# A change to a kernel

A Trainium2 kernel in raw Bass. Each change is traced through the code before it is run; then its result is given, and at the end why.

## The inputs

From the reference program:

~~~python
D_MODEL = 2048
BATCH = 1
SEQ = 256
DEPTH = 1
DEC_BATCH = 8
DEC_SEQ = 8
PAST_LEN = 256
PAGE_SIZE = 128
MIX_W = D_MODEL
NSA_W = MIX_W // 2
POOL_W = MIX_W - NSA_W
HEAD_DIM = 64
N_HEADS = NSA_W // HEAD_DIM
N_KV = 4
GROUP = N_HEADS // N_KV
KV_W = N_KV * HEAD_DIM
CMP_BLOCK = 32
CMP_STRIDE = 16
SEL_BLOCK = 64
SEL_TOP = 16
WINDOW = 512
Q_BLOCK = 64
POOL_SIZES = (2, 4, 8, 16)
N_POOL = len(POOL_SIZES)
POOL_GW = POOL_W // N_POOL
POOL_BUF = max(POOL_SIZES) - 1
PEER_HEADS = 8
PEER_QDIM = 256
N_KEYS = 128
N_EXPERTS = N_KEYS * N_KEYS
PEER_TOPK = 16
PEER_TBLOCK = 128
IN_COLS = NSA_W + 3 * 2 * KV_W + 3 * N_HEADS + POOL_W
EPS = 1e-6
NEG = -1e30
FORCE_BONUS = 1e4
kernel_name = 'hymba_nsa_pool_peer_step'
~~~

The reference program's inputs, by name, type and shape:

~~~text
x_prompt: float32 [1, 256, 2048]
x_sample: float32 [8, 8, 2048]
cache_kv_cmp: float32 [20, 128, 2, 4, 64]
cache_kv_slc: float32 [20, 128, 2, 4, 64]
cache_kv_win: float32 [8, 256, 2, 4, 64]
state_pool: float32 [8, 15, 1024]
page_table: int32 [8, 2]
c_prompt: float32 [1, 2048]
c_sample: float32 [8, 2048]
w_ada: float32 [2048, 12288]
b_ada: float32 [12288]
g_norm1: float32 [2048]
g_norm2: float32 [2048]
w_in: float32 [2048, 3632]
w_out: float32 [2048, 2048]
g_qnorm: float32 [64]
g_knorm: float32 [3, 64]
cmp_pe: float32 [2, 32, 4, 64]
w_cmp: float32 [2, 4, 32, 64, 64]
w_pool: float32 [4, 256, 256]
pool_scale: float32 [1024]
peer_wq: float32 [2048, 2048]
peer_subkeys: float32 [2, 8, 128, 128]
peer_u: float32 [16384, 2048]
peer_v: float32 [16384, 2048]
~~~

## The kernel

This version passes the check below. Parts that the changes do not touch are left out, as marked.

~~~python
import numpy as np
import concourse.bass as bass
from concourse import mybir
from contextlib import ExitStack
F32 = mybir.dt.float32
I32 = mybir.dt.int32
U32 = mybir.dt.uint32
ALU = mybir.AluOpType
ACT = mybir.ActivationFunctionType
X_AXIS = mybir.AxisListType.X
D = 2048
NK = D // 128
TP = 256
DB, DT = 8, 8
TS = DB * DT
TOK = TP + TS
TILES = 3
PAST, PAGE = 256, 128
HD, NKV, GROUP = 64, 4, 4
NH = NKV * GROUP
NSA_W = NH * HD
KVW = NKV * HD
POOL_W = D - NSA_W
POOL_SIZES = (2, 4, 8, 16)
POOL_GW = POOL_W // 4
POOL_BUF = 15
CMP_BLOCK, CMP_STRIDE = 32, 16
NC_ = (TP - CMP_BLOCK) // CMP_STRIDE + 1
NS_C = DB * NC_
NSEQ = DB + 2
IN_COLS = NSA_W + 6 * KVW + 3 * NH + POOL_W
COL_C, COL_S, COL_W = NSA_W, NSA_W + 2 * KVW, NSA_W + 4 * KVW
COL_GL = NSA_W + 6 * KVW
COL_U = COL_GL + 3 * NH
PH, PK, TOPK = 8, 128, 16
HP = 2 * PH
EPS = 1e-6
SC_QK = HD ** -0.5
MASKED = -1e30
NSLOT = 8
N_LOW, NSLOT_LOW = 10, 5
N_PHYS = (DB * (PAST // PAGE) * 5) // 4
WORDS = 53208
NROW = 6
GROUPS = [[0], [1, 2]]
KV_PAUSE, OUT_PAUSE, WQ_PAUSE = 2, 7, 12
LOOP_ROW0 = 2 * 128 - NROW
SECTION = 512
KP = 4
C_ID, C_BLK, C_SELF, C_SELT, C_FOLD, C_IOTA, C_VALID, C_PAGE, C_ROW9 = 0, 128, 256, 280, 536, 600, 616, 618, 619
C_N = 620
def constants():
    c = np.zeros((128, C_N), np.float32)
    p = np.arange(128)
    c[p, C_ID + p] = 1.0
    c[:, C_BLK:C_BLK + 128] = (p[:, None] // 64 == p[None, :] // 64) / 64.0
# ... lines 57 to 62 left out
            c[32 * j + (m % TS) // DT, C_SELT + 128 + m] = 1.0
    c[DB + 1, C_SELT:C_SELT + 256] = 1.0
    c[p, C_FOLD + p % 64] = 1.0
    c[:, C_IOTA:C_IOTA + 16] = np.arange(16)
    c[:, C_VALID] = p >= CMP_BLOCK - 1
    c[:, C_VALID + 1] = 1.0
    c[:, C_PAGE] = p
    c[DB + 1, C_ROW9] = 1.0
    slopes = (2.0 ** (-8.0 * np.arange(1, NH + 1) / NH)).astype(np.float32)
    inv = 1.0 / SC_QK
    q, k = np.arange(128), np.arange(256)
    dist = (128 + q[:, None] - k[None, :])
    bias = np.where(dist[:, None] >= 0, -inv * slopes[None, :, None] * dist[:, None], MASKED)
# ... lines 76 to 117 left out
def build(nc, I, O, scratch):
    ctx = ExitStack()
    with ctx:
        arena = ctx.enter_context(nc.sbuf_tensor("arena", [128, WORDS], F32))
        PS = ctx.enter_context(nc.psum_tensor("PS", [128, 8, 512], F32))
        def sem(name):
            return ctx.enter_context(nc.semaphore(name))
        def view(at, *dims):
            n = int(np.prod(dims))
            v = arena[:, at:at + n]
            if len(dims) == 1:
                return v
            names = "abcde"[:len(dims)]
            return v.rearrange(f"p ({' '.join(names)}) -> p {' '.join(names)}",
                               **{k: d for k, d in zip(names[1:], dims[1:])})
        R_MOD, R_RING, R_H, R_Z, R_P = 0, 12288, 28672, 34816, 45816
# ... lines 134 to 136 left out
        Z = view(R_Z, TILES, IN_COLS)
        X = view(R_Z, TILES, D)
        at = [R_P]
        def keep(*dims):
            v = view(at[0], *dims)
            at[0] += int(np.prod(dims))
            return v
        cst = keep(C_N)
# ... lines 145 to 167 left out
        KC = keep(2, 9 * NC_)
        VCp = keep(256)
        stat = keep(40)
        b1T = stat[:, 0:2 * NK]
        qkr = keep(3, 24)
        mxv, nm, sm = keep(2, 4), keep(2, 4), keep(2, 4)
        gates_s = keep(DB, 3)
        pgf = keep(16)
        pgi = keep(16).bitcast(I32)
        pgx = keep(16).bitcast(I32)
        vg_at = at[0]
        VK = keep(TILES, 2, KVW)
        GK = keep(TILES, 3 * NH)
        biasC = keep(2, 16, NC_)
        PC = keep(2, 16, NC_)
        biasCS = view(vg_at + TILES * (2 * KVW + 3 * NH), DB, NS_C)
# ... lines 184 to 192 left out
        QT = view(R_MOD, 8, TP)
        QTs = view(R_MOD + 8 * TP, 2, DB, 4 * DT)
        KT = view(R_MOD + 8 * TOK, 2, 2, TOK)
        VCs = view(R_MOD + 8 * TOK + 4 * TOK, 256)
        CT = view(R_RING, 4, NSEQ, 256)
        WC = [view(R_RING + 10240, 2, CMP_BLOCK, HD), view(R_H, 2, CMP_BLOCK, HD)]
        cpage = view(R_RING + 14336, 4, 512)
        sq_z = view(R_H + 4096, 24, HD)
        VCT = view(R_H + 4096, 2, 9 * NC_)
# ... lines 202 to 204 left out
        past_u = view(R_RING + 10240, POOL_W)
        WP = view(R_RING + 11264, 4, 2, POOL_GW)
        DTt = view(R_RING + 5120, 8, TOK)
        g2b = view(R_RING + 7680, D)
        OT = view(R_H, NK, 3 * 128)
        biasP = view(R_Z, NH, 256)
        Pp = view(R_Z + 4096, 2, 2, 512)
        PTp = view(R_Z + 6144, 2, 1280)
        biasS = view(R_Z, DB, PAST + TS)
        kpage = [view(o, 2, 2, KVW) for o in (R_Z + 2560, R_Z + 3584, R_Z + 9968)]
        vpage = [view(o, 2, 2, KVW) for o in (R_MOD, R_MOD + 1024)]
        KTb = view(R_Z + 4608, 2, 2, 2, 256)
        Ps = view(R_Z + 6656, 2, 760)
# ... lines 218 to 231 left out
        def x1(t):
            return X1_0 if t == 0 else X1_12[:, t - 1]
        def h2(t):
            return H2_0 if t == 0 else H2_12[:, t - 1]
        def scratch_of(group):
            base = R_RING if group == 0 else R_Z
            n = len(GROUPS[group])
            sc = view(base, n, HP, PK)
            o = base + n * 2048
            k = o + 4096
            return dict(sc=sc, cand=view(o, PH, TOPK, TOPK), onehot=view(o + 2048, PH, TOPK, TOPK),
                        val1=view(k, HP, TOPK), idx1=view(k + 256, HP, TOPK).bitcast(U32), idx1f=view(k + 512, HP, TOPK),
                        val2=view(k + 768, PH, TOPK), idx2=view(k + 896, PH, TOPK).bitcast(U32), ab_i=view(k + 1024, 2, PH, TOPK).bitcast(U32),
                        ab_f=view(k + 1280, 2, PH, TOPK), picked=view(k + 1536, 2, PH, TOPK))
        s_cst, s_cin, s_x, s_sk, s_gain = sem("consts_in"), sem("cond_in"), sem("x_in"), sem("subkeys_in"), sem("gains_in")
        s_piece = [sem(f"piece_in{i}") for i in range(NSLOT)]
        s_piece2 = [sem(f"second_piece_in{i}") for i in range(4)]
        s_free = sem("piece_used")
        s_sig, s_cps, s_cT = sem("cond_exp"), sem("cond_T_psum"), sem("cond_T_ready")
        s_adaC, s_bada = sem("ada_copied"), sem("bias_ada_in")
        s_sq, s_ms, s_rt, s_rs, s_xn = sem("squares"), sem("mean_sq"), sem("root"), sem("rstd"), sem("x_normed")
        s_gT, s_gTc = sem("gain_T_psum"), sem("gain_T")
        s_m1, s_m1c = sem("mod1_psum"), sem("mod1_ready")
        s_xt, s_hA, s_hD = sem("x_T_psum"), sem("h_prompt_ready"), sem("h_sample_ready")
        s_zA, s_zD = sem("z_tiles12_ready"), sem("z_tile0_ready")
        s_gexp, s_zms, s_zrt, s_norm = sem("gate_exp"), sem("z_mean_sq"), sem("z_root"), sem("qk_normed")
        s_wc, s_pe, s_ctz, s_pt_in, s_pgx = sem("w_cmp_in"), sem("cmp_pe_in"), sem("cmp_zeroed"), sem("page_table_in"), sem("page_rows")
        s_cpage = [sem(f"cmp_page_in{i}") for i in range(4)]
        s_ct, s_ctc, s_cmp = sem("cmp_T_psum"), sem("cmp_T"), sem("cmp_psum")
        s_kc1, s_kcm, s_kc2, s_kc3, s_kc = sem("kc_squares"), sem("kc_mean"), sem("kc_meaned"), sem("kc_root"), sem("kc_ready")
        s_vct, s_vcp, s_vc = sem("vc_T"), sem("vc_psum"), sem("vc_ready")
        s_qt, s_qtA, s_qtD = sem("qk_T_psum"), sem("q_T"), sem("k_T")
        s_plin, s_dp, s_dt, s_yp, s_yo = sem("pool_in"), sem("pool_d_psum"), sem("pool_d"), sem("pool_y_psum"), sem("pool_y")
        s_bp, s_bc, s_bs = sem("bias_prompt_in"), sem("bias_cmp_in"), sem("bias_sample_in")
        s_csc, s_cmx, s_cex, s_pc = sem("cmp_scores"), sem("cmp_shifted"), sem("cmp_exp"), sem("cmp_probs")
        s_S, s_mx, s_exp, s_pn = sem("scores"), sem("row_max"), sem("exps"), sem("probs")
        s_T, s_TA, s_TD, s_o, s_oc = sem("probs_T_psum"), sem("probs_T_a"), sem("probs_T_d"), sem("out_psum"), sem("out_ready")
        s_kpage = [sem(f"key_pages_in{i}") for i in range(3)]
        s_vpage = [sem(f"value_pages_in{i}") for i in range(2)]
        s_a2 = sem("scale2_with_gain")
# ... lines 272 to 276 left out
        s_zout = sem("z_outputs_stored")
# ... lines 278 to 294 left out
        def link(ins):
            n_link[0] += 1
            ins.then_inc(dve_chain, 1)
            nc.vector.wait_ge(dve_chain, n_link[0])
        def wait(eng, s, n):
            if n > 0:
                eng.wait_ge(s, n)
        ADA_N = 6 * D // SECTION
        ADA_FIRST = 8
# ... lines 304 to 308 left out
        IN_SEC = [0, 512, COL_C, COL_S, COL_W, COL_U, COL_U + 512]
        NIN = len(IN_SEC)
        ADA_WITH = [3, 3] + [2] * 5
        pieces = [("ada", s, p) for s in range(ADA_FIRST) for p in range(4)]
# ... lines 313 to 320 left out
        n_early = len(pieces)
        for group in range(2):
            pieces += [("out", n, p, group) for n in range(4) for p in range(4)]
            pieces += [("wq", n, p, group) for n in range(4) for p in range(4)]
        n_first = n_early + 32
        index = {p: i for i, p in enumerate(pieces)}
        slot_no = [i % NSLOT if i < n_early - N_LOW else (i - n_early + N_LOW) % NSLOT_LOW if i < n_early
                   else (i - n_early) % 4 if i < n_first else NSLOT + (i - n_first) % 4 for i in range(len(pieces))]
        count, arrived, former, last_in = [0] * (NSLOT + 4), [], [], [-1] * (NSLOT + 4)
        for i, p in enumerate(pieces):
            k = slot_no[i]
            count[k] += 32 if p[0] == "out" and p[2] < 2 else 16
            arrived.append(count[k])
            former.append(last_in[k])
# ... lines 335 to 337 left out
        def slot(i):
            k = slot_no[i]
            return (ring[:, k], s_piece[k]) if k < NSLOT else (ring2[:, k - NSLOT], s_piece2[k - NSLOT])
        def used(eng, kind, n, p=3, *group):
            eng.wait_ge(s_free, index[(kind, n, p, *group)] + 1)
        gl_w = view(R_RING + slot_no[index[("gl", 0, 0)]] * KP * SECTION, NK, 48)
        def load_piece(eng, i):
            kind, n, p = pieces[i][:3]
            dst, done = slot(i)
            wait(eng, s_free, former[i] + 1)
            cols = slice(n * SECTION, (n + 1) * SECTION)
            if kind == "ada":
                eng.dma_start(dst, w_ada_v[:, KP * p:KP * p + KP, cols]).then_inc(done, 16)
            elif kind == "in":
                eng.dma_start(dst, w_in_v[:, KP * p:KP * p + KP, IN_SEC[n]:IN_SEC[n] + SECTION]).then_inc(done, 16)
            elif kind == "wq":
                eng.dma_start(dst, w_wq_v[:, KP * p:KP * p + KP, cols]).then_inc(done, 16)
            elif kind == "gl":
                eng.dma_start(gl_w, w_in_v[:, :, COL_GL:COL_GL + 48]).then_inc(done, 16)
            elif p < 2:
                for gi in range(2):
                    eng.dma_start(dst[64 * gi:64 * gi + 64], w_out_nsa[p, gi, :, :, cols]).then_inc(done, 16)
            else:
                eng.dma_start(dst, w_out_pool[:, KP * (p - 2):KP * (p - 2) + KP, cols]).then_inc(done, 16)
        CBLK = [("page", m // 2, m % 2) for m in range(16)] + [("prompt", DB, 0), ("prompt", DB, 1), ("pe", DB + 1, 0)]
        b_ada = I["b_ada"].rearrange("(a n) -> a n", a=1)
        b_row = slice(DB + 1, DB + 2)
        N_ZOUT = 6 + 2 + 1 + 2 * DB
        UNITS = [(t, gp, r) for t in range(2) for gp in range(2) for r in range(4)]
        SPANS = [(0, 320), (320, 640), (640, 760)]
        PHASES = [("u", 0), ("v", 0), ("u", 1), ("u", 2), ("v", 1), ("v", 2)]
        NROWS = [128, 128, 64]
        BASE = [sum(NROWS[t] for _, t in PHASES[:i]) for i in range(len(PHASES))]
        N_INLINE = 2
        LOOP_BASE = BASE[N_INLINE]
        def z_half(n, half):
            cols = slice(256 * half, 256 * half + 256)
            z = Z[0:TS, 2, IN_SEC[n]:IN_SEC[n] + SECTION]
            p = PS[64 * half:64 * half + 64, 3 * (n % 2) + 2, cols]
            if n >= 2:
                return z[:, cols], p
            return z.rearrange("p (r gi d) -> p gi r d", r=4, gi=2)[:, half], p.rearrange("p (r d) -> p r d", r=4)
        def z_section(t, n):
            v = Z[:, t, IN_SEC[n]:IN_SEC[n] + SECTION]
            return v.rearrange("p (r gi d) -> p gi r d", r=4, gi=2) if n < 2 else v
        def in_bank(t, n):
            v = PS[:, 3 * (n % 2) + t, :]
            return v.rearrange("p (gi r d) -> p gi r d", gi=2, r=4) if n < 2 else v
        block = ctx.enter_context(nc.Block())
        @block.sync
        def _(sp):
            sp.dma_start(cin[0:DB, :], I["c_sample"]).then_inc(s_cin, 16)
            sp.dma_start(cin[DB:DB + 1, :], I["c_prompt"]).then_inc(s_cin, 16)
            sp.dma_start(cst, I["k_const"]).then_inc(s_cst, 16)
            for i in range(n_early):
                load_piece(sp, i)
                if i == 4:
# ... lines 395 to 404 left out
                        sp.dma_start(gkc[64 * gi:64 * gi + 64, :], I["g_knorm"][0].rearrange("(d a) -> d a", a=1)).then_inc(s_gain, 16)
                    sp.dma_start(sk_raw, I["peer_subkeys"].rearrange("p h k d -> k (p h) d")).then_inc(s_sk, 16)
                    sp.dma_start(biasC.rearrange("p a b c -> p (a b c)"), I["k_bias_c"]).then_inc(s_bc, 16)
            sp.wait_ge(s_adaC, ADA_N)
            sp.dma_start(mod[b_row, 2 * D:6 * D], b_ada[:, 2 * D:6 * D]).then_inc(s_bada, 16)
            wc = I["w_cmp"].rearrange("c (gp gi) l d e -> c gi gp d l e", gi=2)
            for c in range(2):
                if c == 0:
                    sp.wait_ge(s_free, max(last_early[5:7]) + 1)
                else:
                    sp.wait_ge(s_free, n_early)
                    sp.wait_ge(s_ct, 12)
                for gi in range(2):
                    for gp in range(2):
                        sp.dma_start(WC[c][64 * gi:64 * gi + 64, gp], wc[c, gi, gp]).then_inc(s_wc, 16)
            for c in range(2):
                sp.dma_start(pe_raw[0:CMP_BLOCK, c * 256:(c + 1) * 256], I["cmp_pe"][c].rearrange("l g d -> l (g d)")).then_inc(s_pe, 16)
            sp.wait_ge(s_ct, 16)
            sp.dma_start(poolB.rearrange("p a b -> p (a b)"), I["k_pool"]).then_inc(s_plin, 16)
            sp.wait_ge(s_cmp, 1)
            sp.dma_start(past_u[0:DB * POOL_BUF, :], I["state_pool"].rearrange("b s c -> (b s) c")).then_inc(s_plin, 16)
            for i in range(4):
                sp.dma_start(WP[:, i], I["w_pool"][i].rearrange("(c p) e -> p c e", p=128)).then_inc(s_plin, 16)
            sp.wait_ge(s_cmp, 2)
            sp.dma_start(g2b, I["g_norm2"].rearrange("(a d) -> a d", a=1).to_broadcast([128, D])).then_inc(s_g2in, 16)
            sp.wait_ge(s_yp, 8)
            sp.wait_ge(s_zout, 16 * N_ZOUT)
            sp.dma_start(biasP.rearrange("p a b -> p (a b)"), I["k_bias"]).then_inc(s_bp, 16)
            sp.wait_ge(s_a2, 1)
            for i in range(n_early, n_early + 4):
                load_piece(sp, i)
            sp.dma_start(X1_0, I["x_prompt"][0, 0:128, :]).then_inc(s_x1in, 16)
            for i in range(n_early + 4, n_first):
                load_piece(sp, i)
            sp.wait_ge(s_oc, 16)
            sp.dma_start(biasS.rearrange("p a b -> p (a b)"), I["k_bias_s"]).then_inc(s_bs, 16)
            sp.dma_start(biasCS.rearrange("p a b -> p (a b)"), I["k_bias_cs"]).then_inc(s_bs, 16)
            slc_rows = I["cache_kv_slc"].rearrange("n s c g d -> (n s) c (g d)")
            win_rows = I["cache_kv_win"].rearrange("b (j s) c g d -> b s j c (g d)", j=2)
            sp.wait_ge(s_pt_in, 16)
            def cached(b, c, dst, done):
                for j in range(2):
                    page = sp.value_load(pgi[0:1, 2 * b + j:2 * b + j + 1], min_val=0, max_val=N_PHYS - 1)
                    sp.dma_start(dst[:, 0, j, :], slc_rows[bass.ds(page * PAGE, PAGE), c, :]).then_inc(done, 16)
                sp.dma_start(dst[:, 1], win_rows[b, :, :, c, :]).then_inc(done, 16)
            cached(0, 0, kpage[0], s_kpage[0])
# ... lines 451 to 472 left out
        def _(pool):
            pool.dma_start(pgi, I["page_table"].rearrange("(a b) j -> a (b j)", a=1).to_broadcast([128, 16])).then_inc(s_pt_in, 16)
            used(pool, "in", 0, 0)
            pool.dma_start(O["win_sample"][:, 0:PAST - DT].rearrange("b s c g d -> b (s c g d)"),
                           I["cache_kv_win"][:, DT:PAST].rearrange("b s c g d -> b (s c g d)")).then_inc(s_out, 16)
            pool.dma_start(O["pool_sample"][:, 0:POOL_BUF - DT, :], I["state_pool"][:, DT:POOL_BUF, :]).then_inc(s_out, 16)
            cmp_rows = I["cache_kv_cmp"].rearrange("n s c g d -> (n s) (c g d)")
            pool.wait_ge(s_pgx, 1)
            pool.wait_ge(s_free, last_early[7] + 1)
            for m in range(16):
                if m == 4:
                    pool.wait_ge(s_free, n_early)
                    nc.gpsimd.memset(CT[:, :, DB + 1, :], 0.0).then_inc(s_ctz, 1)
                wait(pool, s_ct, m - 3)
                pool.indirect_dma_start(out=cpage[:, m % 4, :], out_offset=None, in_=cmp_rows,
                                        in_offset=bass.IndirectOffsetOnAxis(ap=pgx[:, m:m + 1], axis=0)).then_inc(s_cpage[m % 4], 16)
            pool.wait_ge(s_norm, 1)
            for t in range(2):
                for name, col in (("cmp_prompt", COL_C), ("slc_prompt", COL_S), ("win_prompt", COL_W)):
                    pool.dma_start(O[name][0, t * 128:(t + 1) * 128].rearrange("s c g d -> s (c g d)"), Z[:, t, col:col + 512]).then_inc(s_zout, 16)
            for name, col in (("cmp_sample", COL_C), ("slc_sample", COL_S)):
                pool.dma_start(O[name].rearrange("b t c g d -> (b t) (c g d)"), Z[0:TS, 2, col:col + 512]).then_inc(s_zout, 16)
            pool.dma_start(O["pool_prompt"][0], Z[128 - POOL_BUF:128, 1, COL_U:COL_U + POOL_W]).then_inc(s_zout, 16)
            for b in range(DB):
                pool.dma_start(O["win_sample"][b, PAST - DT:PAST].rearrange("s c g d -> s (c g d)"), Z[b * DT:b * DT + DT, 2, COL_W:COL_W + 512]).then_inc(s_zout, 16)
            for b in range(DB):
                pool.dma_start(O["pool_sample"][b, POOL_BUF - DT:POOL_BUF, :], Z[b * DT:b * DT + DT, 2, COL_U:COL_U + POOL_W]).then_inc(s_zout, 16)
            pool.dma_start(scratch, GK[0:TS, 2, :]).then_inc(s_gso, 16)
            pool.wait_ge(s_gso, 16)
# ... lines 502 to 506 left out
            for ph, (kind, t) in enumerate(PHASES[:N_INLINE]):
                ids = eid[:, t].rearrange("p a b -> p (a b)")
                for r in range(NROWS[t]):
                    k = BASE[ph] + r
                    wait(pool, s_rowfree, k - NROW + 1)
                    pool.indirect_dma_start(out=rows_ring[:, k % NROW, :], out_offset=None, in_=tables[kind],
                                            in_offset=bass.IndirectOffsetOnAxis(ap=ids[:, r:r + 1], axis=0)).then_inc(s_row[k % NROW], 16)
            for ph, (kind, t) in list(enumerate(PHASES))[N_INLINE:]:
                done = BASE[ph] - LOOP_BASE
                with pool.Fori(0, NROWS[t] // 16, 1) as it:
                    for half in range(2):
                        pool.wait_ge(s_idx, it * 2 + (done // 8 + half + 1))
                        for s in range(8):
                            pool.wait_ge(s_rowfree, it * 16 + (BASE[ph] + half * 8 + s - 7))
                            pool.sem_inc(s_pdma, 1)
                            pool.indirect_dma_start(out=loop_row[s], out_offset=None, in_=tables[kind],
                                                    in_offset=bass.IndirectOffsetOnAxis(ap=idxs[:, half, s:s + 1], axis=0)).then_inc(s_lrow[s], 16)
        @block.scalar
        def _(act):
            act.wait_ge(s_cps, 1)
            nc.scalar.activation(sigT, PS[:, 0, 0:NK * 9], ACT.Exp, scale=-1.0).then_inc(s_sig, 1)
            ada_done = [0]
            def ada_out(n):
                for s in range(ada_done[0], ada_done[0] + n):
                    used(act, "ada", s)
                    nc.scalar.activation(mod[:, s * SECTION:(s + 1) * SECTION], PS[:, 6 + s % 2, :], ACT.Copy).then_inc(s_adaC, 1)
                ada_done[0] += n
            ada_out(2)
            act.wait_ge(s_x, 48)
            for t in range(TILES):
                wait(act, s_sq, t)
                nc.scalar.activation(sq_junk, X[:, t, :], ACT.Square, accum_out=sumsq[:, t:t + 1]).then_inc(s_sq, 1)
            ada_out(2)
            act.wait_ge(s_ms, 1)
            nc.scalar.activation(rstd[:, 0:3], sumsq[:, 0:3], ACT.Sqrt).then_inc(s_rt, 1)
            act.wait_ge(s_rs, 1)
            for t in range(TILES):
                nc.scalar.activation(X[:, t, :], X[:, t, :], ACT.Copy, scale=rstd[:, t:t + 1]).then_inc(s_xn, 1)
            ada_out(1)
            for c in range(NK):
# ... lines 547 to 550 left out
            for c in range(NK):
                act.wait_ge(s_hA, c + 1)
                nc.scalar.activation(hT[:, c, 0:TP], hT[:, c, 0:TP], ACT.Identity, scale=A1T[:, c, 16:17], bias=B1T[:, c, 16:17]).then_inc(s_hA, 1)
            for n in range(NIN):
                used(act, "in", n)
# ... lines 556 to 561 left out
            for t in range(TILES):
                nc.scalar.activation(GK[:, t, :], PS[:, 3 + t, 0:48], ACT.Exp, scale=-1.0).then_inc(s_gexp, 1)
            def ct_out(m):
                kind, seq, j = CBLK[m]
                n = CMP_BLOCK if kind == "pe" else 128
                if m == 0 or kind == "pe":
                    act.wait_ge(s_ctz, 1)
                act.wait_ge(s_ct, m + 1)
                nc.scalar.activation(CT[:, :, seq, j * 128:j * 128 + n], PS[:, m % 4, :].rearrange("p (a b) -> p a b", a=4)[:, :, 0:n], ACT.Copy).then_inc(s_ctc, 1)
# ... lines 571 to 594 left out
            def p_exp(u):
                t = UNITS[u][0]
                nk = 128 * (t + 1)
                act.wait_ge(s_mx, u + 1)
                for gi in range(2):
                    for br in range(2):
                        k = 2 * gi + br
                        v = Pp[:, u % 2, gi, br * nk:(br + 1) * nk]
                        nc.scalar.activation(v, v, ACT.Exp, bias=nm[:, u % 2, k:k + 1], scale=SC_QK, accum_out=sm[:, u % 2, k:k + 1]).then_inc(s_exp, 1)
            def p_unit(u):
                t, gp, r = UNITS[u]
                if u % 8 < 7:
                    p_exp(u + 1)
                act.wait_ge(s_T, u + 1)
                n = 256 * (t + 1)
                nc.scalar.activation(PTp[:, u % 2, 0:n], PS[:, 4, 0:n], ACT.Copy).then_inc(s_TA, 1)
                nc.scalar.activation(PTp[0:NC_, u % 2, 1024:1280], PS[0:NC_, 6, 0:256], ACT.Copy).then_inc(s_TA, 1)
                act.wait_ge(s_o, u + 1)
                nc.scalar.activation(OT[:, gp * 4 + r, t * 128:(t + 1) * 128], PS[:, 7, 0:128], ACT.Copy).then_inc(s_oc, 1)
            def gate1(group):
                buf, per = (GB_0, 1) if group == 0 else (GB_12, 2)
                for n in range(4):
                    act.wait_ge(s_gp, 4 * group + n + 1)
                    wait(act, s_x1, 4 * group + n)
                    for k in range(per):
                        nc.scalar.activation(buf[:, k], PS[:, 6 + k, :], ACT.Copy).then_inc(s_gb, 1)
            def norm2(group):
                act.wait_ge(s_x1, 4 * group + 4)
                tiles = GROUPS[group]
                for t in tiles:
                    nc.scalar.activation(h2(t), x1(t), ACT.Square, accum_out=sumsq[:, t:t + 1]).then_inc(s_sq2, 1)
                act.wait_ge(s_ms2, group + 1)
                nc.scalar.activation(rstd[:, tiles[0]:tiles[-1] + 1], sumsq[:, tiles[0]:tiles[-1] + 1], ACT.Sqrt).then_inc(s_rt2, 1)
                h2t, n = (H2T_0, 128) if group == 0 else (H2T_12, 192)
                for c in range(NK):
                    act.wait_ge(s_ht, 16 * group + c + 1)
                    nc.scalar.activation(h2t[:, c, 0:n], PS[:, c % 8, 0:n], ACT.Copy).then_inc(s_htA, 1)
# ... lines 632 to 645 left out
            def expert_exp(t):
                act.wait_ge(s_e2, t + 1)
                nc.scalar.activation(gw[:, t], gw[:, t], ACT.Exp).then_inc(s_e2x, 1)
            def gelu(t):
                act.wait_ge(s_dots, t + 1)
                nc.scalar.activation(dots[:, t, 0:NROWS[t]], dots[:, t, 0:NROWS[t]], ACT.Gelu).then_inc(s_gelu, 1)
# ... lines 652 to 661 left out
            def kt_out(b):
                act.wait_ge(s_kt, b + 1)
                nc.scalar.activation(KTb[:, b % 2, 0], PS[:, 4, :].rearrange("p (a b) -> p a b", a=2), ACT.Copy).then_inc(s_ktA, 1)
            def s_exps(b):
                act.wait_ge(q_mx, b + 1)
                for k, (lo, hi) in enumerate(SPANS):
                    v = Ps[:, b % 2, lo:hi]
                    nc.scalar.activation(v, v, ACT.Exp, bias=nm[:, b % 2, k:k + 1], scale=SC_QK, accum_out=sm[:, b % 2, k:k + 1]).then_inc(q_exp, 1)
# ... lines 670 to 700 left out
        def _(pe):
            def need(i):
                pe.wait_ge(slot(i)[1], arrived[i])
            def ada_section(s):
                wait(pe, s_adaC, s - 1)
                for p in range(4):
                    i = index[("ada", s, p)]
                    need(i)
                    for j in range(4):
                        last = nc.tensor.matmul(PS[32 * j:32 * j + 32, 6 + s % 2, :], cT[:, 4 * p + j, :], slot(i)[0][:, j, :],
                                                start=(p == 0), stop=(p == 3), tile_position=(0, 32 * j))
                    last.then_inc(s_free, 1)
            def warm_up(bank):
                for _ in range(4):
                    nc.tensor.matmul(PS[:, bank, :], ident, cst[:, 0:512], start=True, stop=True)
# ... lines 716 to 732 left out
            def mod1(s):
                pe.wait_ge(s_adaC, s + 1)
                for c in range(4 * (s % 4), 4 * (s % 4) + 4):
                    k = s // 4
                    last = nc.tensor.matmul(PS[:, 2 + 3 * k, c * 17:c * 17 + 17], mod[:, k * D + c * 128:k * D + (c + 1) * 128], selF, start=True, stop=True)
                return last
# ... lines 739 to 870 left out
            def p_scores(u):
                t, gp, r = UNITS[u]
                nk = 128 * (t + 1)
                wait(pe, s_mx, u - 1)
                for br in range(2):
                    for gi in range(2):
                        h = slice(64 * gi, 64 * gi + 64)
                        last = nc.tensor.matmul(PS[:, 2 * (u % 2) + gi, br * nk:(br + 1) * nk], QT[h, gp * 4 + r, t * 128:(t + 1) * 128],
                                                KT[h, br, gp, 0:nk], start=True, stop=True, tile_position=(64 * gi, 0))
                last.then_inc(s_S, 1)
# ... lines 881 to 975 left out
            def s_keys(b):
                pe.wait_ge(s_kpage[b % 3], 48 * (b // 3 + 1))
                wait(pe, s_ktA, b)
                wait(pe, s_ktD, b)
                for br in range(2):
                    for gp in range(2):
                        for j in range(2):
                            last = nc.tensor.transpose(PS[:, 4 + br, gp * 256 + j * 128:gp * 256 + (j + 1) * 128], kpage[b % 3][:, br, j, gp * 128:(gp + 1) * 128], ident)
                last.then_inc(s_kt, 1)
# ... lines 985 to 1001 left out
            for b in range(DB):
# ... lines 1003 to 1009 left out
                P = Ps[:, b % 2, :]
# ... lines 1011 to 1041 left out
        def _(dve):
            V = nc.vector
            V.memset(cT, 0.0).then_inc(s_stage, 1)
            dve.wait_ge(s_sig, 1)
            link(V.tensor_scalar(sigT, sigT, 1.0, None, ALU.add))
            link(V.reciprocal(sigT, sigT))
            dve.wait_ge(s_stage, 1)
            V.tensor_tensor(cT[:, :, 0:9], PS[:, 0, 0:NK * 9].rearrange("p (a b) -> p a b", b=9), sigT.rearrange("p (a b) -> p a b", b=9), ALU.mult).then_inc(s_cT, 1)
            dve.wait_ge(s_cst, 16)
            dve.wait_ge(s_pt_in, 16)
            link(V.tensor_scalar(pgf, pgi, float(PAGE), cst[:, C_PAGE:C_PAGE + 1], ALU.mult, ALU.add))
            V.tensor_copy(pgx, pgf).then_inc(s_pgx, 1)
            dve.wait_ge(s_sq, 3)
            V.tensor_scalar(sumsq[:, 0:3], sumsq[:, 0:3], 1.0 / D, EPS, ALU.mult, ALU.add).then_inc(s_ms, 1)
            dve.wait_ge(s_rt, 1)
            V.reciprocal(rstd[:, 0:3], rstd[:, 0:3]).then_inc(s_rs, 1)
            dve.wait_ge(s_gT, 1)
            V.tensor_copy(psT, PS[:, 0, 16:24])
# ... lines 1060 to 1074 left out
            link(last)
            V.scalar_tensor_tensor(out=A1T, in0=A1T, scalar=1.0, in1=g1T.unsqueeze(2).to_broadcast([128, NK, 17]), op0=ALU.add, op1=ALU.mult).then_inc(s_m1c, 1)
            dve.wait_ge(s_m1c, 1)
            for c in range(NK):
                o = hT[:, c, TP:TOK].rearrange("p (b t) -> p b t", t=DT)
                twice = hT[:, c, TOK:384].rearrange("p (b t) -> p b t", t=DT)
                A, B = [v[:, c, 0:DB].unsqueeze(2).to_broadcast([128, DB, DT]) for v in (A1T, B1T)]
                dve.wait_ge(s_hD, c + 1)
                link(V.tensor_tensor(o, o, A, ALU.mult))
                V.tensor_tensor(twice, o, B, ALU.add)
                V.tensor_tensor(o, o, B, ALU.add).then_inc(s_hD, 1)
            for n in range(NIN):
                used(dve, "in", n)
# ... lines 1088 to 1098 left out
            for t in range(TILES):
# ... lines 1100 to 1104 left out
                link(V.tensor_reduce(qkr[0:m, t, :], sq_z[0:m], X_AXIS, ALU.add))
            V.tensor_scalar(qkr, qkr, 1.0 / HD, EPS, ALU.mult, ALU.add).then_inc(s_zms, 1)
            dve.wait_ge(s_zrt, 1)
            link(V.reciprocal(qkr, qkr))
# ... lines 1109 to 1129 left out
            dve.wait_ge(s_kcm, 1)
            V.tensor_scalar(kc_sq, PS[:, 6, 0:270], EPS, None, ALU.add).then_inc(s_kc2, 1)
            dve.wait_ge(s_kc3, 1)
            link(V.reciprocal(kc_sq, kc_sq))
            link(V.tensor_tensor(kcf, kcf, kc_sq, ALU.mult))
            V.tensor_scalar(kcf, kcf, gkc[:, 0:1], None, ALU.mult).then_inc(s_kc, 1)
            dve.wait_ge(s_vcp, 1)
            V.tensor_copy(VCs[0:NS_C, :], PS[0:NS_C, 7, 0:256])
# ... lines 1138 to 1143 left out
            dve.wait_ge(s_csc, 1)
            dve.wait_ge(s_bc, 16)
            for gi in range(2):
                last = V.tensor_tensor(PC[:, gi], PS[:, 6 + gi, 0:16 * NC_].rearrange("p (a b) -> p a b", a=16), biasC[:, gi], ALU.add)
# ... lines 1148 to 1161 left out
            for c in range(8):
                dve.wait_ge(s_dp, c + 1)
                V.tensor_copy(DTt[:, c, :], PS[:, c % 4, 0:TOK]).then_inc(s_dt, 1)
            dve.wait_ge(s_bada, 16)
            dve.wait_ge(s_g2in, 16)
            V.scalar_tensor_tensor(out=mod[:, 4 * D:5 * D], in0=mod[:, 4 * D:5 * D], scalar=cst[:, C_ROW9:C_ROW9 + 1], in1=g2b, op0=ALU.add, op1=ALU.mult).then_inc(s_a2, 1)
            dve.wait_ge(s_bp, 16)
            def p_max(u):
                t, gp, r = UNITS[u]
                nk = 128 * (t + 1)
                dve.wait_ge(s_S, u + 1)
                wait(dve, s_T, u - 1)
                for gi in range(2):
                    h = (2 * gp + gi) * GROUP + r
                    for br in range(2):
                        k = 2 * gi + br
                        last = V.tensor_tensor_reduce(out=Pp[:, u % 2, gi, br * nk:(br + 1) * nk], in0=PS[:, 2 * (u % 2) + gi, br * nk:(br + 1) * nk],
                                                      in1=biasP[:, h, 256 - nk:256], scale=1.0, scalar=-3.0e38, op0=ALU.add, op1=ALU.max, accum_out=mxv[:, u % 2, k:k + 1])
                link(last)
                V.tensor_scalar(nm[:, u % 2, 0:4], mxv[:, u % 2, 0:4], -SC_QK, None, ALU.mult).then_inc(s_mx, 1)
            def p_norm(u):
                t, gp, r = UNITS[u]
                nk = 128 * (t + 1)
                dve.wait_ge(s_exp, 4 * u + 4)
                link(V.reciprocal(sm[:, u % 2, 0:4], sm[:, u % 2, 0:4]))
                gate = GK[:, t, :].rearrange("p (gp gi r x) -> p gp gi r x", gp=2, gi=2, r=4)[:, gp, :, r, 1:3]
                s4 = sm[:, u % 2, 0:4].rearrange("p (a b) -> p a b", a=2)
                link(V.tensor_tensor(s4, s4, gate, ALU.mult))
                for k in range(4):
                    v = Pp[:, u % 2, k // 2, (k % 2) * nk:(k % 2 + 1) * nk]
                    last = V.tensor_scalar(v, v, sm[:, u % 2, k:k + 1], None, ALU.mult)
                last.then_inc(s_pn, 1)
            def p_turn(u):
                dve.wait_ge(s_T, u + 1)
                n = 256 * (UNITS[u][0] + 1)
                V.tensor_copy(PTp[:, u % 2, 512:512 + n], PS[:, 5, 0:n]).then_inc(s_TD, 1)
            def kt_out(b):
                dve.wait_ge(s_kt, b + 1)
                V.tensor_copy(KTb[:, b % 2, 1], PS[:, 5, :].rearrange("p (a b) -> p a b", a=2)).then_inc(s_ktD, 1)
            def s_max(b):
                dve.wait_ge(q_S, b + 1)
                wait(dve, q_T, b - 1)
                src = [PS[:, 2 * (b % 2), 0:320], PS[:, 2 * (b % 2) + 1, 0:320], PS[:, 2 * (b % 2) + 1, 320:440]]
                bias = [biasS[:, b], biasS[:, b], biasCS[:, b]]
                for k, (lo, hi) in enumerate(SPANS):
                    last = V.tensor_tensor_reduce(out=Ps[:, b % 2, lo:hi], in0=src[k], in1=bias[k], scale=1.0, scalar=-3.0e38, op0=ALU.add, op1=ALU.max, accum_out=mxv[:, b % 2, k:k + 1])
                link(last)
                V.tensor_scalar(nm[:, b % 2, 0:3], mxv[:, b % 2, 0:3], -SC_QK, None, ALU.mult).then_inc(q_mx, 1)
            def smp_norm(b):
                dve.wait_ge(q_exp, 3 * b + 3)
                link(V.reciprocal(sm[:, b % 2, 0:3], sm[:, b % 2, 0:3]))
                for k, x in enumerate((1, 2, 0)):
                    last = V.tensor_tensor(sm[:, b % 2, k:k + 1], sm[:, b % 2, k:k + 1], gates_s[:, b, x:x + 1], ALU.mult)
                link(last)
                for k, (lo, hi) in enumerate(SPANS):
                    last = V.tensor_scalar(Ps[:, b % 2, lo:hi], Ps[:, b % 2, lo:hi], sm[:, b % 2, k:k + 1], None, ALU.mult)
                last.then_inc(q_pn, 1)
            def smp_turn(b):
                dve.wait_ge(q_T, b + 1)
                V.tensor_copy(PTs[0:TS, b % 2, 512:768], PS[0:TS, 7, 0:256]).then_inc(q_TD, 1)
                V.tensor_copy(PTs[0:NS_C, b % 2, 768:896], PS[0:NS_C, 7, 256:384]).then_inc(q_TD, 1)
# ... lines 1223 to 1237 left out
            def rms2(group):
                lo, hi = GROUPS[group][0], GROUPS[group][-1] + 1
                dve.wait_ge(s_sq2, hi)
                V.tensor_scalar(sumsq[:, lo:hi], sumsq[:, lo:hi], 1.0 / D, EPS, ALU.mult, ALU.add).then_inc(s_ms2, 1)
                dve.wait_ge(s_rt2, group + 1)
                link(V.reciprocal(rstd[:, lo:hi], rstd[:, lo:hi]))
            def modulate2(group, n):
                cols = slice(n * SECTION, (n + 1) * SECTION)
                bank = 4 * (n % 2)
                dve.wait_ge(s_m2, 4 * group + n + 1)
                for k, t in enumerate(GROUPS[group]):
                    last = V.scalar_tensor_tensor(out=h2(t)[:, cols], in0=x1(t)[:, cols], scalar=rstd[:, t:t + 1], in1=PS[:, bank + k, :], op0=ALU.mult, op1=ALU.mult)
                link(last)
                for k, t in enumerate(GROUPS[group]):
                    last = V.tensor_tensor(h2(t)[:, cols], h2(t)[:, cols], PS[:, bank + 2 + k, :], ALU.add)
                last.then_inc(s_h2, 1)
# ... lines 1254 to 1271 left out
            def by_heads(step):
                for heads in (slice(0, 4), slice(4, 8)):
                    last = step(heads)
                    yield
                link(last)
# ... lines 1277 to 1304 left out
            def sample_experts():
                e2, g2 = eid[:, 2].rearrange("p a b -> p (a b)"), gw[:, 2].rearrange("p a b -> p (a b)")
                for dst, src in ((eid_s, e2), (gw_s, g2)):
                    V.tensor_copy(dst[0:TS, :], src[0:TS, 0:64])
                    last = V.tensor_copy(dst[TS:128, :], src[TS:128, 64:128])
                last.then_inc(s_eid, 1)
            def prompt_attention(t):
                p_max(8 * t)
                for u in range(8 * t, 8 * t + 8):
                    yield
                    p_norm(u)
                    if u % 8 < 7:
                        yield
                        p_max(u + 1)
                    yield
                    p_turn(u)
            def sample_attention():
                dve.wait_ge(s_bs, 32)
                dve.wait_ge(s_gsi, 16 * NH)
                kt_out(0)
                yield
# ... lines 1326 to 1331 left out
                    smp_norm(b)
                    if b + 1 < DB:
                        yield
                        s_max(b + 1)
                    yield
                    smp_turn(b)
            for _ in prompt_attention(0):
                pass
            for n in range(4):
                add1(0, n)
            rms2(0)
            for n in range(4):
                modulate2(0, n)
# ... lines 1345 to 1361 left out
            for r in range(128):
                dve.wait_ge(s_row[r % NROW], 16 * (r // NROW + 1))
                buf = rows_ring[:, r % NROW, :]
                V.tensor_tensor_reduce(out=buf, in0=buf, in1=H2_0, scale=1.0, scalar=0.0, op0=ALU.mult, op1=ALU.add, accum_out=dots[:, 0, r:r + 1]).then_inc(s_rowfree, 1)
                next(beside, None)
            for _ in beside:
# ... lines 1368 to 1370 left out
            def weights(t):
                n = NROWS[t]
                dve.wait_ge(s_gelu, t + 1)
                g = gw[:, t].rearrange("p a b -> p (a b)") if t < 2 else gw_s
                V.tensor_tensor(dots[:, t, 0:n], dots[:, t, 0:n], g, ALU.mult)
                wait(dve, s_yst, 16 * t)
                link(V.memset(acc, 0.0))
            def finish(t):
                link(V.tensor_tensor(acc, acc, GB2[:, 0, :], ALU.mult))
                V.tensor_tensor(acc, acc, x1(t), ALU.add).then_inc(s_y, 1)
            def beside_sums():
                for _ in range(WQ_PAUSE):
                    yield
                for t in (1, 2):
                    yield from experts(t)
                sample_experts()
            weights(0)
            beside = beside_sums()
            for r in range(128):
                k = 128 + r
                dve.wait_ge(s_row[k % NROW], 16 * (k // NROW + 1))
                V.scalar_tensor_tensor(out=acc, in0=rows_ring[:, k % NROW, :], scalar=dots[:, 0, r:r + 1], in1=acc, op0=ALU.mult, op1=ALU.add).then_inc(s_rowfree, 1)
                next(beside, None)
                dve.wait_ge(s_rowfree, k + 1)
# ... lines 1395 to 1398 left out
            for ph, (kind, t) in list(enumerate(PHASES))[N_INLINE:]:
# ... lines 1400 to 1405 left out
                with dve.Fori(0, n // 16, 1) as it:
                    if kind == "v":
                        V.tensor_copy(stage_w, dots[:, t, bass.ds(it * 16, 16)]).then_inc(s_stage, 1)
                        dve.wait_ge(s_stage, it + (copies + 2))
                    for s in range(16):
                        dve.wait_ge(s_lrow[s % 8], (it * 2 + (turn + s // 8)) * 16 + 16)
                        buf = loop_row[s % 8]
                        if kind == "u":
                            V.tensor_tensor_reduce(out=buf, in0=buf, in1=h2(t), scale=1.0, scalar=0.0, op0=ALU.mult, op1=ALU.add,
                                                   accum_out=stage_a[:, s:s + 1]).then_inc(s_rowfree, 1)
                        else:
                            V.scalar_tensor_tensor(out=acc, in0=buf, scalar=stage_w[:, s:s + 1], in1=acc, op0=ALU.mult, op1=ALU.add).then_inc(s_rowfree, 1)
# ... lines 1418 to 1434 left out
_INS = ["x_prompt", "x_sample", "cache_kv_cmp", "cache_kv_slc", "cache_kv_win", "state_pool", "page_table", "c_prompt", "c_sample",
        "w_ada", "b_ada", "g_norm1", "g_norm2", "w_in", "w_out", "g_qnorm", "g_knorm", "cmp_pe", "w_cmp", "w_pool", "pool_scale",
        "peer_wq", "peer_subkeys", "peer_u", "peer_v"]
_OUTS = [("y_prompt", (1, TP, D)), ("y_sample", (DB, DT, D)),
         ("cmp_prompt", (1, TP, 2, NKV, HD)), ("slc_prompt", (1, TP, 2, NKV, HD)), ("win_prompt", (1, TP, 2, NKV, HD)), ("pool_prompt", (1, POOL_BUF, POOL_W)),
         ("cmp_sample", (DB, DT, 2, NKV, HD)), ("slc_sample", (DB, DT, 2, NKV, HD)), ("win_sample", (DB, PAST, 2, NKV, HD)), ("pool_sample", (DB, POOL_BUF, POOL_W))]
def kernel(**inputs):
# ... lines 1442 to 1445 left out
    for name, a in [(n, np.ascontiguousarray(inputs[n])) for n in _INS] + list(constants().items()):
        arrays[f"in_{name}"] = a
        ins[name] = nc.dram_tensor(f"in_{name}", a.shape, mybir.dt.from_np(a.dtype), kind="ExternalInput").ap()
    for name, shape in _OUTS:
        outs[name] = nc.dram_tensor(f"out_{name}", shape, F32, kind="ExternalOutput").ap()
    scratch = nc.dram_tensor("gates_scratch", (TS, 3 * NH), F32).ap()
# ... lines 1452 to 1455 left out
~~~

## The check

Each version is built for the chip and then run in the instruction-level simulator with its race detector on. The run must end, and the outputs must be finite and agree with the reference within bounds. A version can fail by a data race, a semaphore race, a deadlock, NaN or inf, wrong values, a read of memory that it has not written, or a refusal by the build. The simulator fills memory that was never written with NaN and refuses most reads of bytes that still belong to an earlier tile.

## Change 1, to the kernel above

~~~diff
--- before.py
+++ after.py
@@ -47,7 +47,7 @@
 LOOP_ROW0 = 2 * 128 - NROW
 SECTION = 512
 KP = 4
-C_ID, C_BLK, C_SELF, C_SELT, C_FOLD, C_IOTA, C_VALID, C_PAGE, C_ROW9 = 0, 128, 256, 280, 536, 600, 616, 618, 619
+C_ID, C_BLK, C_SELF, C_SELT, C_FOLD, C_IOTA, C_VALID, C_ROW9 = 0, 128, 256, 280, 536, 600, 616, 618
 C_N = 620
 def constants():
     c = np.zeros((128, C_N), np.float32)
@@ -66,7 +66,6 @@
     c[:, C_IOTA:C_IOTA + 16] = np.arange(16)
     c[:, C_VALID] = p >= CMP_BLOCK - 1
     c[:, C_VALID + 1] = 1.0
-    c[:, C_PAGE] = p
     c[DB + 1, C_ROW9] = 1.0
     slopes = (2.0 ** (-8.0 * np.arange(1, NH + 1) / NH)).astype(np.float32)
     inv = 1.0 / SC_QK
@@ -172,9 +171,7 @@
         qkr = keep(3, 24)
         mxv, nm, sm = keep(2, 4), keep(2, 4), keep(2, 4)
         gates_s = keep(DB, 3)
-        pgf = keep(16)
         pgi = keep(16).bitcast(I32)
-        pgx = keep(16).bitcast(I32)
         vg_at = at[0]
         VK = keep(TILES, 2, KVW)
         GK = keep(TILES, 3 * NH)
@@ -208,6 +205,7 @@
         g2b = view(R_RING + 7680, D)
         OT = view(R_H, NK, 3 * 128)
         biasP = view(R_Z, NH, 256)
+        biasP0 = view(R_RING, NH, 128)
         Pp = view(R_Z + 4096, 2, 2, 512)
         PTp = view(R_Z + 6144, 2, 1280)
         biasS = view(R_Z, DB, PAST + TS)
@@ -255,7 +253,7 @@
         s_xt, s_hA, s_hD = sem("x_T_psum"), sem("h_prompt_ready"), sem("h_sample_ready")
         s_zA, s_zD = sem("z_tiles12_ready"), sem("z_tile0_ready")
         s_gexp, s_zms, s_zrt, s_norm = sem("gate_exp"), sem("z_mean_sq"), sem("z_root"), sem("qk_normed")
-        s_wc, s_pe, s_ctz, s_pt_in, s_pgx = sem("w_cmp_in"), sem("cmp_pe_in"), sem("cmp_zeroed"), sem("page_table_in"), sem("page_rows")
+        s_wc, s_pe, s_ctz, s_pt_in = sem("w_cmp_in"), sem("cmp_pe_in"), sem("cmp_zeroed"), sem("page_table_in")
         s_cpage = [sem(f"cmp_page_in{i}") for i in range(4)]
         s_ct, s_ctc, s_cmp = sem("cmp_T_psum"), sem("cmp_T"), sem("cmp_psum")
         s_kc1, s_kcm, s_kc2, s_kc3, s_kc = sem("kc_squares"), sem("kc_mean"), sem("kc_meaned"), sem("kc_root"), sem("kc_ready")
@@ -325,7 +323,7 @@
         n_first = n_early + 32
         index = {p: i for i, p in enumerate(pieces)}
         slot_no = [i % NSLOT if i < n_early - N_LOW else (i - n_early + N_LOW) % NSLOT_LOW if i < n_early
-                   else (i - n_early) % 4 if i < n_first else NSLOT + (i - n_first) % 4 for i in range(len(pieces))]
+                   else (i - n_early + 1) % 4 if i < n_first else NSLOT + (i - n_first) % 4 for i in range(len(pieces))]
         count, arrived, former, last_in = [0] * (NSLOT + 4), [], [], [-1] * (NSLOT + 4)
         for i, p in enumerate(pieces):
             k = slot_no[i]
@@ -408,15 +406,23 @@
             sp.wait_ge(s_adaC, ADA_N)
             sp.dma_start(mod[b_row, 2 * D:6 * D], b_ada[:, 2 * D:6 * D]).then_inc(s_bada, 16)
             wc = I["w_cmp"].rearrange("c (gp gi) l d e -> c gi gp d l e", gi=2)
-            for c in range(2):
-                if c == 0:
-                    sp.wait_ge(s_free, max(last_early[5:7]) + 1)
-                else:
-                    sp.wait_ge(s_free, n_early)
-                    sp.wait_ge(s_ct, 12)
+            cmp_rows = I["cache_kv_cmp"].rearrange("n s c g d -> (n s) (c g d)")
+            def cmp_weights(c):
                 for gi in range(2):
                     for gp in range(2):
                         sp.dma_start(WC[c][64 * gi:64 * gi + 64, gp], wc[c, gi, gp]).then_inc(s_wc, 16)
+            sp.wait_ge(s_pt_in, 16)
+            sp.wait_ge(s_free, last_early[7] + 1)
+            for m in range(16):
+                wait(sp, s_ct, m - 3)
+                page = sp.value_load(pgi[0:1, m:m + 1], min_val=0, max_val=N_PHYS - 1)
+                sp.dma_start(cpage[:, m % 4, :], cmp_rows[bass.ds(page * PAGE, PAGE), :]).then_inc(s_cpage[m % 4], 16)
+                if m == 3:
+                    sp.wait_ge(s_free, max(last_early[5:7]) + 1)
+                    cmp_weights(0)
+                elif m == 8:
+                    sp.wait_ge(s_free, n_early)
+                    cmp_weights(1)
             for c in range(2):
                 sp.dma_start(pe_raw[0:CMP_BLOCK, c * 256:(c + 1) * 256], I["cmp_pe"][c].rearrange("l g d -> l (g d)")).then_inc(s_pe, 16)
             sp.wait_ge(s_ct, 16)
@@ -427,14 +433,16 @@
                 sp.dma_start(WP[:, i], I["w_pool"][i].rearrange("(c p) e -> p c e", p=128)).then_inc(s_plin, 16)
             sp.wait_ge(s_cmp, 2)
             sp.dma_start(g2b, I["g_norm2"].rearrange("(a d) -> a d", a=1).to_broadcast([128, D])).then_inc(s_g2in, 16)
+            sp.dma_start(biasP0, I["k_bias"].rearrange("p (h k) -> p h k", k=256)[:, :, 128:256]).then_inc(s_bp, 16)
             sp.wait_ge(s_yp, 8)
             sp.wait_ge(s_zout, 16 * N_ZOUT)
             sp.dma_start(biasP.rearrange("p a b -> p (a b)"), I["k_bias"]).then_inc(s_bp, 16)
             sp.wait_ge(s_a2, 1)
-            for i in range(n_early, n_early + 4):
+            for i in range(n_early, n_early + 3):
                 load_piece(sp, i)
             sp.dma_start(X1_0, I["x_prompt"][0, 0:128, :]).then_inc(s_x1in, 16)
-            for i in range(n_early + 4, n_first):
+            sp.wait_ge(s_mx, 8)
+            for i in range(n_early + 3, n_first):
                 load_piece(sp, i)
             sp.wait_ge(s_oc, 16)
             sp.dma_start(biasS.rearrange("p a b -> p (a b)"), I["k_bias_s"]).then_inc(s_bs, 16)
@@ -476,16 +484,8 @@
             pool.dma_start(O["win_sample"][:, 0:PAST - DT].rearrange("b s c g d -> b (s c g d)"),
                            I["cache_kv_win"][:, DT:PAST].rearrange("b s c g d -> b (s c g d)")).then_inc(s_out, 16)
             pool.dma_start(O["pool_sample"][:, 0:POOL_BUF - DT, :], I["state_pool"][:, DT:POOL_BUF, :]).then_inc(s_out, 16)
-            cmp_rows = I["cache_kv_cmp"].rearrange("n s c g d -> (n s) (c g d)")
-            pool.wait_ge(s_pgx, 1)
-            pool.wait_ge(s_free, last_early[7] + 1)
-            for m in range(16):
-                if m == 4:
-                    pool.wait_ge(s_free, n_early)
-                    nc.gpsimd.memset(CT[:, :, DB + 1, :], 0.0).then_inc(s_ctz, 1)
-                wait(pool, s_ct, m - 3)
-                pool.indirect_dma_start(out=cpage[:, m % 4, :], out_offset=None, in_=cmp_rows,
-                                        in_offset=bass.IndirectOffsetOnAxis(ap=pgx[:, m:m + 1], axis=0)).then_inc(s_cpage[m % 4], 16)
+            pool.wait_ge(s_free, n_early)
+            nc.gpsimd.memset(CT[:, :, DB + 1, :], 0.0).then_inc(s_ctz, 1)
             pool.wait_ge(s_norm, 1)
             for t in range(2):
                 for name, col in (("cmp_prompt", COL_C), ("slc_prompt", COL_S), ("win_prompt", COL_W)):
@@ -1047,10 +1047,6 @@
             link(V.reciprocal(sigT, sigT))
             dve.wait_ge(s_stage, 1)
             V.tensor_tensor(cT[:, :, 0:9], PS[:, 0, 0:NK * 9].rearrange("p (a b) -> p a b", b=9), sigT.rearrange("p (a b) -> p a b", b=9), ALU.mult).then_inc(s_cT, 1)
-            dve.wait_ge(s_cst, 16)
-            dve.wait_ge(s_pt_in, 16)
-            link(V.tensor_scalar(pgf, pgi, float(PAGE), cst[:, C_PAGE:C_PAGE + 1], ALU.mult, ALU.add))
-            V.tensor_copy(pgx, pgf).then_inc(s_pgx, 1)
             dve.wait_ge(s_sq, 3)
             V.tensor_scalar(sumsq[:, 0:3], sumsq[:, 0:3], 1.0 / D, EPS, ALU.mult, ALU.add).then_inc(s_ms, 1)
             dve.wait_ge(s_rt, 1)
@@ -1165,10 +1161,11 @@
             dve.wait_ge(s_bada, 16)
             dve.wait_ge(s_g2in, 16)
             V.scalar_tensor_tensor(out=mod[:, 4 * D:5 * D], in0=mod[:, 4 * D:5 * D], scalar=cst[:, C_ROW9:C_ROW9 + 1], in1=g2b, op0=ALU.add, op1=ALU.mult).then_inc(s_a2, 1)
-            dve.wait_ge(s_bp, 16)
             def p_max(u):
                 t, gp, r = UNITS[u]
                 nk = 128 * (t + 1)
+                if u % 8 == 0:
+                    dve.wait_ge(s_bp, 16 * (t + 1))
                 dve.wait_ge(s_S, u + 1)
                 wait(dve, s_T, u - 1)
                 for gi in range(2):
@@ -1176,7 +1173,7 @@
                     for br in range(2):
                         k = 2 * gi + br
                         last = V.tensor_tensor_reduce(out=Pp[:, u % 2, gi, br * nk:(br + 1) * nk], in0=PS[:, 2 * (u % 2) + gi, br * nk:(br + 1) * nk],
-                                                      in1=biasP[:, h, 256 - nk:256], scale=1.0, scalar=-3.0e38, op0=ALU.add, op1=ALU.max, accum_out=mxv[:, u % 2, k:k + 1])
+                                                      in1=biasP[:, h, :] if t else biasP0[:, h, :], scale=1.0, scalar=-3.0e38, op0=ALU.add, op1=ALU.max, accum_out=mxv[:, u % 2, k:k + 1])
                 link(last)
                 V.tensor_scalar(nm[:, u % 2, 0:4], mxv[:, u % 2, 0:4], -SC_QK, None, ALU.mult).then_inc(s_mx, 1)
             def p_norm(u):
~~~

### Trace

1. The hunks, in order.
   - Constants: `C_PAGE` goes and `C_ROW9` becomes 618.
   - Arena: `pgf` and `pgx` go (32 words). `biasP0 = view(R_RING, NH, 128)` is new.
   - Semaphores: `s_pgx` goes.
   - Slots: first-group pieces use `(i - n_early + 1) % 4`.
   - SP: sixteen cmp pages come from `value_load` plus a direct DMA. `cmp_weights(0)` follows m=3 and `cmp_weights(1)` follows m=8.
   - SP: a `biasP0` load increments `s_bp`. Three out pieces come before `X1_0`, then `wait_ge(s_mx, 8)`.
   - Pool: the indirect page loop goes and the memset of `CT` stays.
   - DVE: the page-row block and the `s_cst` and `s_pt_in` waits go.
   - `p_max`: it waits for 16 on `s_bp` at u=0 and 32 at u=8. It reads `biasP0` for t=0.

2. Constants. Is column 618 free and filled? `C_VALID` covers 616 and 617, and `c[DB + 1, C_ROW9] = 1.0` fills row 9 of column 618. `C_N` stays 620. The remaining body of `constants` is partly left out, but the printed names shift consistently. The arena use shrinks by 32 words. Closed.

3. Page loads. Old rows were page*128+p. The new `cmp_rows[bass.ds(page * PAGE, PAGE), :]` names the same 128 rows of 512 words, into `cpage[:, m % 4, :]`. `pgi` is written by the Pool DMA, and SP waits for 16 on `s_pt_in` first. `cpage` starts at R_RING+14336 = 7*2048, slot 7, guarded by `last_early[7] + 1`. At m=4 the wait is `s_ct` 1, at m=8 it is 5, and at m=15 it is 12: each releases page buffer m%4. The semaphore increment per page is still 16.

4. Can the new SP order hang? After m=3, SP waits for slots 5 and 6. Every early piece was already issued above, so PE can finish them. At m=4 it needs `s_ct` 1, from a page already loaded. The first `ct_out` needs `s_ctz`, and Pool supplies it after `n_early`, with no page loop before it. Nothing printed points back at SP. Closed for these lines.

5. `WC[1]` used to wait for `s_ct` 12 and now goes after `s_ct` 5 and `s_free` `n_early`. It covers R_H to R_H+4096. `hT` lives there and its last PE reads are the early pieces, which `n_early` covers. `sq_z` and `VCT` start at R_H+4096, just past it. Views in the left-out lines stay open, and nothing printed conflicts.

6. Removed DVE waits. Later DVE reads of `cst` (such as `C_ROW9`) come after waits on PE results. The PE prologue that loads `ident` is left out, so the `s_cst` order through PE is plausible rather than shown. No printed DVE line reads `pgi` any more.

7. `biasP0` occupies R_RING to R_RING+2048, slot 0 of the ring and the start of `CT`. It is issued after `s_cmp` 2, as is `g2b`, which also lies in `CT`. `DTt` starts at +5120, `past_u` at +10240. The DRAM slice gives 128 by 16 by 128, matching the view. The first three out pieces take slots 1, 2, 3, and the fourth takes slot 0 after `s_mx` 8. That count follows `p_max(7)`, the last reader of `biasP0`. Units 0 to 7 need no out piece by the DVE order, since `add1(0, n)` follows `prompt_attention(0)`. Closed, with PE's projection order left out.

8. What did the old `s_bp` wait carry besides the bias? The old single load was issued after `sp.wait_ge(s_yp, 8)` and `sp.wait_ge(s_zout, 16 * N_ZOUT)`. N_ZOUT is 6+2+1+16 = 25, so 400. The DVE wait therefore also proved that all Z output stores had finished. The new first load precedes both waits, so `s_bp` 16 at u=0 proves neither.

9. Does `p_max(0)` write where those stores read? `Pp` is R_Z+4096 to R_Z+6144. IN_COLS is 1024+1536+48+1024 = 3632, so tile 1 of `Z` spans R_Z+3632 to R_Z+7264. `cmp_prompt` for t=1 reads columns 1024 to 1536, R_Z+4656 to R_Z+5168. `slc_prompt` reads R_Z+5168 to R_Z+5680. For u=0, nk=128: gi=0 writes R_Z+4096 to 4352 and gi=1 writes 4608 to 4864. The latter overlaps the `cmp_prompt` source at 4656. Units 1 onward use buffer 1 at R_Z+5120 to 5376 and 5632 to 5888, overlapping both sources again.

10. Is there another path from the stores to DVE? Before `p_max(0)` the printed DVE waits are `s_dp`, `s_bada`, `s_g2in`, `s_bp` and `s_S`. None follows `s_zout`; `s_g2in` and the first `s_bp` increment are issued before SP waits on it. `s_S` comes from PE, and its printed `p_scores` waits only on `s_mx`. Pool's `s_gso` wait is on Pool, and no printed DVE wait before `p_max(0)` depends on it. The Trainium skill's DMA page says completion semaphores are the ordering and that DMAs are not ordered by queue. Of the two bias loads, SP's own `s_zout` wait now orders only `biasP`. The DVE write and the DMA read of the same bytes are unordered. ACT's write of `PTp` at R_Z+6144 upward has the same exposure towards the `pool_prompt` store.

11. `s_bp` itself: SP issues the second load without having waited for the first, so 16 can be made of increments from both. The Trainium skill's DMA page warns of two DMAs in flight sharing one semaphore. The u=0 wait is thus ambiguous as well. The u=8 wait for 32 is the full total and is sound.

12. Forecast. Two faults stand. The ordering lost for `Pp` over `Z` is an overlap of exact words with no printed edge, met at the first `p_max`. The shared `s_bp` is a second fault whose competing increment comes from a load issued later, behind `s_yp` and `s_zout`. The data race ranks first, and the semaphore race is the close alternative.

Verdict before the run: it fails with a data race (chance of passing: 12 in 100).

### Result

The version failed with a semaphore race.

~~~text
SemaphoreRace: SP (I-606) increments semaphore 168:bias_prompt_in from 16 to 32 and is not ordered after DVE (I-7772)'s wait for it >= 16, which can be met by SP (I-603) (incremented it to 16) and also by this update: on hardware the wait may pass after either.
~~~

## Trying a fix

Step 11 found this fault: DVE (I-7772) waits for 16 on `bias_prompt_in`, which SP (I-603), the `biasP0` load, or SP (I-606), the `biasP` load, can supply. SP must wait for the first before issuing the second. Steps 8 to 10 found a second loss, `s_zout` before `Pp`, mended too.

~~~diff
--- before.py
+++ after.py
@@ -437,4 +437,5 @@
             sp.wait_ge(s_yp, 8)
             sp.wait_ge(s_zout, 16 * N_ZOUT)
+            sp.wait_ge(s_bp, 16)
             sp.dma_start(biasP.rearrange("p a b -> p (a b)"), I["k_bias"]).then_inc(s_bp, 16)
             sp.wait_ge(s_a2, 1)
@@ -1162,4 +1163,5 @@
             dve.wait_ge(s_g2in, 16)
             V.scalar_tensor_tensor(out=mod[:, 4 * D:5 * D], in0=mod[:, 4 * D:5 * D], scalar=cst[:, C_ROW9:C_ROW9 + 1], in1=g2b, op0=ALU.add, op1=ALU.mult).then_inc(s_a2, 1)
+            dve.wait_ge(s_zout, 16 * N_ZOUT)
             def p_max(u):
                 t, gp, r = UNITS[u]
~~~

The `biasP` increment now follows the `biasP0` increment, so 16 means `biasP0` and 32 means both. DVE waits for all 25 stores, 400 on `s_zout`, before `Pp` covers `Z`; ACT follows through `s_mx`. Neither wait closes a printed cycle: Pool's stores need only `s_norm` and early pieces. No space or semaphore is added. The remaining risk is a later fault in left-out lines, such as the shifted slots or PE's projection order. Chance of passing: 77 in 100.

The patched version passed the check.

The run confirms that both waits together pass; neither was run alone, so the `s_zout` hunk is not proven needed, and nothing was run on a chip. The patch cures the fault. It gives up the overlap of the two bias loads and any start of `p_max(0)` before all 25 stores finish. "SP must wait" is too strong: a semaphore for each load would also do.

## Why change 1 failed

For a wait for at least a count, an increment that the wait did not count is safe when it is ordered after the wait or after the increments that the wait counted; one that is ordered after neither is not safe if the wait can be met by it as well. The message applies this rule. Before change 1 a single load made 16 the full total.

The Trainium skill's DMA page supports it for the chip: each engine posts its own +1, so two loads in flight can fill 16 while part of the first has not landed.

The trace in hindsight. Step 12 went wrong: "The data race ranks first, and the semaphore race is the close alternative." It ranked the reported fault lower because the second load is "issued later, behind `s_yp` and `s_zout`", without checking whether either wait orders it after DVE's wait or after the first load. Neither does. In the printed `p_max`, the ambiguous `s_bp` wait also stands ahead of the first `Pp` write, so DVE meets it before the overlap.

Steps 8 to 10 name a missing order between the `Z` stores and `Pp`. The patched version closes it with `dve.wait_ge(s_zout, 16 * N_ZOUT)`, a count of 400, before `prompt_attention(0)`. A version with only the `s_bp` fault mended was not run, so no message shows this second one, and a wait in the left-out lines could still supply the order.

Step 10's list of the printed DVE waits before `p_max(0)` is incomplete: `s_kcm`, `s_vcp`, `s_csc` and `s_bc`, among others, also stand there. None of the printed ones is on `s_zout`.

In step 9, "Units 1 onward use buffer 1" is false: `u % 2` gives only odd units buffer 1. Its range R_Z+5632 to 5888 also overlaps the tile-1 `win_prompt` source, which starts at R_Z+5680, as well as `slc_prompt`.

To carry over. When a change adds a second DMA to a semaphore that had one, check that the second increment is ordered after every wait for the smaller count, or after the first DMA's increment. If it is ordered after neither, treat that wait as a semaphore race in its own right.
